# A change to a kernel

A Trainium2 kernel in Tile for eight cores. Each change is traced through the code before it is run; then its result is given, and at the end why.

## The inputs

From the reference program:

~~~python
D_MODEL = 2048
BATCH = 1
SEQ = 256
DEPTH = 2
CHUNK = 64
N_EVEN = (DEPTH + 1) // 2
N_ODD = DEPTH // 2
A_HEADS = 8
A_DK = 128
A_DV = 128
A_WIDTH = A_HEADS * A_DV
B_GROUPS = 8
B_GROUP_DIM = 128
B_WIDTH = B_GROUPS * B_GROUP_DIM
SGU_BLOCK = 128
AB_IN = 4 * A_WIDTH + 2 * B_WIDTH
AB_MIX = A_WIDTH + B_WIDTH
C_HEADS = 32
C_KV_HEADS = 4
C_GROUP = C_HEADS // C_KV_HEADS
HEAD_DIM = 64
WINDOW = 128
WINDOW_CHUNKS = WINDOW // CHUNK
KW = WINDOW_CHUNKS * CHUNK
QKV_DIM = (C_HEADS + 2 * C_KV_HEADS) * HEAD_DIM
ATTN_SCALE = HEAD_DIM ** -0.5
NUM_BUCKETS = 32
MAX_DISTANCE = 128
D_FF = -(-8 * D_MODEL // (3 * 256)) * 256
EPS = 1e-6
kernel_name = "hybrid_hgrn2_sgu_swa_sink_trunk"
_drawn_inputs = setup_float32
def setup_float32(seed: int = 0) -> dict:
    key = jax.random.key(0)
    ks = jax.random.split(key, 17)
    f32 = jnp.float32
    nrm = lambda k, shape, s: jax.random.normal(k, shape, f32) * s
    return {
        "x": nrm(ks[0], (BATCH, SEQ, D_MODEL), 1.0),
        "mix_norm": 1.0 + nrm(ks[1], (DEPTH, D_MODEL), 0.02),
        "ffn_norm": 1.0 + nrm(ks[2], (DEPTH, D_MODEL), 0.02),
        "final_norm": 1.0 + nrm(ks[3], (D_MODEL,), 0.02),
        "w_ab_in": nrm(ks[4], (N_EVEN, D_MODEL, AB_IN), D_MODEL ** -0.5),
        "a_lb_raw": nrm(ks[5], (N_EVEN, A_HEADS * A_DK), 1.0),
        "a_out_norm": 1.0 + nrm(ks[6], (N_EVEN, A_WIDTH), 0.02),
        "b_v_norm": 1.0 + nrm(ks[7], (N_EVEN, B_WIDTH), 0.02),
        "b_spatial_w": nrm(ks[8], (N_EVEN, B_GROUPS, SGU_BLOCK, SGU_BLOCK), SGU_BLOCK ** -0.5),
        "b_spatial_b": 1.0 + nrm(ks[9], (N_EVEN, B_GROUPS, SGU_BLOCK), 0.1),
        "w_ab_out": nrm(ks[10], (N_EVEN, AB_MIX, D_MODEL), AB_MIX ** -0.5),
        "w_qkv": nrm(ks[11], (N_ODD, D_MODEL, QKV_DIM), D_MODEL ** -0.5),
        "c_sinks": nrm(ks[12], (N_ODD, C_HEADS), 0.5),
        "w_c_out": nrm(ks[13], (N_ODD, C_HEADS * HEAD_DIM, D_MODEL), (C_HEADS * HEAD_DIM) ** -0.5),
        "rel_bias": nrm(ks[14], (NUM_BUCKETS, C_HEADS), 0.5),
        "w_ffn_in": nrm(ks[15], (DEPTH, D_MODEL, 2 * D_FF), D_MODEL ** -0.5),
        "w_ffn_out": nrm(ks[16], (DEPTH, D_FF, D_MODEL), D_FF ** -0.5),
    }
def setup_float32(seed=0):
    import zlib
    import numpy as np
    out = dict(_drawn_inputs(seed))
    spreads = {}
    factors = {'mix_norm': 2.891,
     'ffn_norm': 8.621,
     'final_norm': 25.416,
     'a_out_norm': 18.354,
     'b_v_norm': 22.985,
     'c_sinks': 179.03,
     'b_spatial_b': 3.789,
     'rel_bias': 8.0}
    for name, (base, spread) in spreads.items():
        noise = np.random.default_rng([zlib.crc32(name.encode()), seed]).standard_normal(out[name].shape)
        drawn = base * np.exp(spread * noise) if base else spread * noise
        out[name] = __import__('jax').numpy.asarray(drawn.astype(out[name].dtype))
    for name, factor in factors.items():
        out[name] = (out[name] * factor).astype(out[name].dtype)
    return out
def setup_inputs():
    return {k: jnp.asarray(v).astype(jnp.bfloat16) for k, v in setup_float32(0).items()}
~~~

## The kernel

This version passes the check below. Parts that the changes do not touch are left out, as marked.

~~~python
import contextlib
import math
import ml_dtypes
import numpy as np
import concourse.bass as bass
import concourse.tile as tile
from concourse import mybir
BF = mybir.dt.bfloat16
F32 = mybir.dt.float32
ALU = mybir.AluOpType
ACTF = mybir.ActivationFunctionType
AX = mybir.AxisListType
DEP_NOSYNC = mybir.DependencyInfo(mybir.DependencyClass.NoSync, mybir.DependencyReason.DATA)
DEP_SYNC = mybir.DependencyInfo(mybir.DependencyClass.Sync, mybir.DependencyReason.DATA)
D = 2048
FF = 704
EPS = 1e-6
NEG = -1e30
LEVELS = [1, 2, 4, 8, 16, 32, 64]
MAX_WEIGHT_DMAS = 3
def input_shard_spec():
    c = ("core_a", "core_b", "hbm")
    return {
        "ffn_norm": (None, c),
        "final_norm": (c,),
        "a_out_norm": (None, c),
        "b_v_norm": (None, c),
        "b_spatial_w": (None, c, None, None),
        "b_spatial_b": (None, c, None),
        "w_ab_out": (None, None, c),
        "c_sinks": (None, c),
        "w_c_out": (None, None, c),
        "rel_bias": (None, c),
        "w_ffn_out": (None, c, None),
    }
def _bucket(rel):
    n = np.abs(rel)
    nf = np.maximum(n, 1).astype(np.float32)
    large = 8 + (np.log(nf / np.float32(8)) / np.float32(math.log(16)) * np.float32(8)).astype(np.int32)
    large = np.minimum(large, 15)
    return np.where(rel > 0, 16, 0) + np.where(n < 8, n, large)
def _tables():
    bf = ml_dtypes.bfloat16
    eye = np.eye(128, dtype=np.float32)
    s = np.arange(128)[:, None]
    t = np.arange(128)[None, :]
    masks = np.zeros((128, 8, 128), np.float32)
    masks[:, 0] = eye
    for i, m in enumerate(LEVELS):
        masks[:, i + 1] = (s // (2 * m) == t // (2 * m)) & (s % (2 * m) < m) & (t % (2 * m) >= m)
    u = np.arange(320)
    onehot = (np.arange(32)[:, None] == _bucket(127 - u)[None, :]).astype(np.float32)
    return masks.reshape(128, 1024).astype(bf), onehot.astype(bf)
SEM = 160
DMA_ISSUE, DMA_START, DMA_DONE = 390, 1100, 900
SEND_START, SEND_DONE = 600, 700
TABLE_LOAD = 1283
class Base:
    def __init__(self, name, make, tag=None, bufs=1, span=None):
        self.name, self.make, self.tag, self.bufs, self.span = name, make, tag, bufs, span
        self.real = None
        self.writers, self.readers = [], []
        self.uses = 0
    def get(self):
        if self.real is None:
            self.real = self.make()
        return self.real
class Lazy:
    def __init__(self, base, steps=()):
        self.base, self.steps = base, steps
    def _add(self, f):
        return Lazy(self.base, self.steps + (f,))
    def __getitem__(self, key):
        return self._add(lambda a: a[key])
    def rearrange(self, *p, **k):
        return self._add(lambda a: a.rearrange(*p, **k))
    def unsqueeze(self, d):
        return self._add(lambda a: a.unsqueeze(d))
    def to_broadcast(self, sh):
        return self._add(lambda a: a.to_broadcast(sh))
    def get(self):
        a = self.base.get()
        for f in self.steps:
            a = f(a)
        return a
def _get(v):
    if isinstance(v, Lazy):
        return v.get()
    return v
class Op:
    __slots__ = ("eng", "fn", "dur", "kind", "size", "table", "preds", "succs", "first", "touch", "prio", "cls", "end", "start", "npred", "tail", "idx")
class Recorder:
    def __init__(self):
        self.ops = []
        self.cls = 0
        self.tiles = []
    def tile(self, name, make, tag=None, bufs=1, span=None):
        b = Base(name, make, tag, bufs, span)
        if span is not None:
            b.under = [o for o in self.tiles if o.span is not None and o.span[0] < span[1] and span[0] < o.span[1]]
        self.tiles.append(b)
        return Lazy(b)
    def add(self, eng, fn, dur, writes, reads, kind="op", size=0, table=None, after=()):
        op = Op()
        op.eng, op.fn, op.dur, op.kind, op.size, op.table = eng, fn, dur, kind, size, table
        op.cls, op.idx = self.cls, len(self.ops)
        op.preds, op.succs = {}, []
        op.first, op.touch = [], []
        def dep(p, data):
            if p is not op:
                op.preds[p.idx] = op.preds.get(p.idx, False) or data
        for p in after:
            dep(p, False)
        wb, rb = [], []
        for v in reads:
            if isinstance(v, Lazy) and v.base not in rb:
                rb.append(v.base)
        for v in writes:
            if isinstance(v, Lazy) and v.base not in wb:
                wb.append(v.base)
        for b in rb:
            for p in b.writers:
                dep(p, True)
        for b in wb:
            if not b.readers and b.span is not None:
                for o in b.under:
                    for p in o.writers + o.readers:
                        dep(p, True)
            if not b.writers and b.tag is not None:
                op.first.append(b)
            if b.readers:
                for p in b.readers:
                    dep(p, True)
                for p in b.writers:
                    dep(p, False)
                b.writers, b.readers = [op], []
            else:
                for p in b.writers:
                    if p.eng == eng:
                        dep(p, False)
                b.writers.append(op)
        for b in rb:
            if b not in wb:
                b.readers.append(op)
        for b in set(rb + wb):
            b.uses += 1
            op.touch.append(b)
        self.ops.append(op)
        return op
# ... lines 150 to 159 left out
        free = {}
        dma_free = 0.0
        table = None
# ... lines 163 to 233 left out
class Eng:
    def __init__(self, rec, name, eng, base, per):
        self.rec, self.name, self.eng, self.base, self.per = rec, name, eng, base, per
    def __call__(self, n, speed=1.0, table=None, after=(), dur=None, rw=False):
        me = self
        class Call:
# ... lines 240 to 251 left out
                    def fn():
                        getattr(me.eng, method)(*[_get(a) for a in args], **{k: _get(v) for k, v in kw.items()})
# ... lines 254 to 257 left out
def kernel(tc, ins, outs):
# ... lines 259 to 263 left out
    pid = nc.sync.partition_id()
    T = nc.tensor
    rec = Recorder()
    with contextlib.ExitStack() as es:
        cpool = es.enter_context(tc.sbuf_pool(name="const", bufs=1))
        rp = es.enter_context(tc.sbuf_pool(name="recv", bufs=1))
        bpool = es.enter_context(tc.sbuf_pool(name="big", bufs=1))
        apool = es.enter_context(tc.sbuf_pool(name="act", bufs=2))
        pp = es.enter_context(tc.psum_pool(name="ps", bufs=7))
        def bank():
            return rec.tile("bank", lambda: pp.tile([128, 512], F32, name="bank", tag="bank", bufs=7), "bank", 7)
        def bank_bf():
            return rec.tile("bank", lambda: pp.tile([128, 1024], BF, name="bank", tag="bank", bufs=7), "bank", 7)
        def const(shape, dt, name):
            return rec.tile(name, lambda: cpool.tile(shape, dt, name=name))
        def big(shape, dt, name, off):
            size = math.prod(shape[1:]) * (4 if dt == F32 else 2)
            return rec.tile(name, lambda: bpool.tile(shape, dt, name=name, offset=off * 1024), span=(off * 1024, off * 1024 + size))
        def act(shape, dt, name, tag=None, bufs=2):
            tag = tag or name
            return rec.tile(name, lambda: apool.tile(shape, dt, name=name, tag=tag, bufs=bufs), tag, bufs)
        dummy_w = cpool.tile([128, 512], BF, name="dummy_w")
        dummy_b = pp.tile([128, 512], F32, name="dummy_b", tag="dummy", bufs=1)
        def warm(ns):
            for _ in range(int(ns // 262)):
                T.matmul(dummy_b[:], dummy_w[:, 0:128], dummy_w[:], start=True, stop=True)
        wq_list, wq_last, sp_ops = [], [None], []
        def wdma(dst, src, size, throttle=True):
            after = []
            if throttle and len(sp_ops) >= MAX_WEIGHT_DMAS:
                after = [sp_ops[-MAX_WEIGHT_DMAS]]
            def fn():
                i = nc.sync.dma_start(out=_get(dst), in_=src)
                if throttle:
                    if len(wq_list) >= MAX_WEIGHT_DMAS:
                        tc.add_manual_dep(i.ins, wq_list[-MAX_WEIGHT_DMAS].ins.name, DEP_SYNC, reason="throttle")
                    wq_list.append(i)
                if wq_last[0] is not None:
                    tc.add_manual_dep(i.ins, wq_last[0].ins.name, DEP_NOSYNC, reason="order")
                wq_last[0] = i
            o = rec.add("SP", fn, DMA_ISSUE, [dst], [], kind="dma", size=size * 1000)
            for p in after:
                o.preds[p.idx] = True
            if throttle:
                sp_ops.append(o)
            return o
        def mm(out_ap, pairs, n, first=True, last=True, check=False, cost=1.0, after=()):
            def fn():
                o = out_ap.get()
                for i, (l, r) in enumerate(pairs):
                    T.matmul(o, _get(l), _get(r), start=(first and i == 0), stop=(last and i == len(pairs) - 1), skip_group_check=check)
            return rec.add("PE", fn, len(pairs) * max(n * 0.52, 27) * cost, [out_ap], [v for p in pairs for v in p], after=after)
        def tr(items, n=128):
            def fn():
                for o, i, e in items:
                    T.transpose(_get(o), _get(i), _get(e))
            return rec.add("PE", fn, len(items) * 68, [o for o, _, _ in items], [v for _, i, e in items for v in (i, e)])
        recv = {}
        for h in (0, 1):
            for nm, shape, dt in ((f"mixg{h}", [128, 8, 256], BF), (f"xg{h}", [128, 8, 256], BF), (f"xss{h}", [128, 8], F32), (f"yss{h}", [128, 8], F32)):
                recv[nm] = rp.tile(shape, dt, name=nm)
        recv["vss"] = rp.tile([128, 16], F32, name="vss")
        recv_l = {}
        for nm, r in recv.items():
            recv_l[nm] = rec.tile(nm, lambda r=r: r)
        with tc.collective(replica_groups=[list(range(8))], sems=25, shared_outs=[r[:] for r in recv.values()]) as cc:
            sem_i = [0]
            def exchange(name, src, alltoall=False):
                key = name.replace("a2a", "mixg").replace("yg", "xg")
                dst = recv[key]
                def fn():
                    sem = cc.sems[sem_i[0]]
                    sem_i[0] += 1
                    if alltoall:
                        inc = cc.remote_dma_broadcast_einops(dst[:], src.get(), remote_sem=sem, rearrange="R p S f -> S p R f")
                    else:
                        d = dst[:].rearrange("p (r f) -> p r f", r=8) if len(dst.shape) == 2 else dst[:]
                        inc = cc.remote_dma_broadcast_einops(d, src.get(), remote_sem=sem, repeat="R p f -> S p R f")
                    cc.wait_inc(sem, inc, acquire=[dst[:]])
                rec.add("POOL", fn, 60, [recv_l[key]], [src], kind="send", size=1460 if dst.shape[-1] == 256 else 25)
                return recv_l[key]
            V = Eng(rec, "DVE", nc.vector, 70, 1.043)
            S = Eng(rec, "ACT", nc.scalar, 70, 0.834)
            G = Eng(rec, "POOL", nc.gpsimd, 100, 2.0)
            nc.vector.memset(dummy_w[:], 0.0)
            _record(rec, nc, ins, out, const, big, act, bank, bank_bf, wdma, mm, tr, exchange, V, S, G, pid, t_masks, t_onehot)
            E = mybir.EngineType
            with tc.manual_schedule(engines={E.PE, E.Activation, E.DVE, E.Pool}):
                rec.run(warm)
def _record(rec, nc, ins, out, const, big, act, bank, bank_bf, wdma, mm, tr, exchange, V, S, G, pid, t_masks, t_onehot):
    def t1k(name):
        return act([128, 256], F32, name, "t1k", 8)
    def t05(name):
        return act([128, 128], F32, name, "t05", 6)
    rec.cls = 9
# ... lines 359 to 366 left out
    def load_ab(g):
        for kh in (0, 1):
            w = big([128, 8, 128], BF, f"wab{g}{kh}", g * 4 + kh * 2)
            wdma(w[:], wab_src[g][:, kh * 8:kh * 8 + 8, bass.ds(pid * 128, 128)], 1.46)
            for k in range(8):
                wab[g, kh * 8 + k] = w[:, k, :]
# ... lines 373 to 396 left out
    wdma(relb[:], ins["rel_bias"][:, :], .01, False)
    wabo_src = ins["w_ab_out"][0].rearrange("(a s p) n -> p a s n", p=128, a=2)
    wabo = []
    for a in (0, 1):
        w = big([128, 8, 256], BF, f"wabo{a}", 24 + 4 * a)
        wdma(w[:], wabo_src[:, a], 1.58)
        wabo.append(w)
    def load_ffn_in(l, off):
        src = ins["w_ffn_in"][l].rearrange("(k p) (u c) -> u p k c", p=128, u=2)
        a, b = {}, {}
        for u in (0, 1):
            for kh in (0, 1):
                w = big([128, 8, 256], BF, f"wfa{l}{u}{kh}", off + u * 8 + kh * 4)
                wdma(w[:], src[u][:, kh * 8:kh * 8 + 8, bass.ds(pid * FF, 256)], 1.58)
                for k in range(8):
                    for j in (0, 1):
                        a[u, kh * 8 + k, j] = w[:, k, j * 128:j * 128 + 128]
        for kh in range(4):
            ks = slice(kh * 4, kh * 4 + 4)
            w = big([128, 4, 896], BF, f"wfb{l}{kh}", off + 16 + kh * 7)
            wdma(w[:, :, 0:448], src[0][:, ks, bass.ds(pid * FF + 256, 448)], 1.39)
            wdma(w[:, :, 512:896], src[1][:, ks, bass.ds(pid * FF + 256, 384)], 1.19)
            wdma(w[:, :, 448:512], src[1][:, ks, bass.ds(pid * FF + 640, 64)], .37)
            for k in range(4):
                for c in range(7):
                    b[kh * 4 + k, c] = w[:, k, c * 128:c * 128 + 128]
        return a, b
    def load_ffn_out(l, off):
        r = []
        src = ins["w_ffn_out"][l]
        for q in range(4):
            w = big([128, 6, 512], BF, f"wfo{l}{q}", off + 6 * q)
            cs = slice(q * 512, q * 512 + 512)
            wdma(w[:, 0:5, :], src[0:640, cs].rearrange("(k p) n -> p k n", p=128), 1.97)
            wdma(w[0:64, 5, :], src[640:704, cs], .2, False)
            V(512, speed=.5).memset(w[64:128, 5, :], 0.0)
            r.append(w)
        return r
    ones_f = const([128, 128], F32, "ones_f")
    ones_b = const([128, 128], BF, "ones_b")
    eye_b = const([128, 128], BF, "eye_b")
    eye_f = const([128, 128], F32, "eye_f")
    mhalf = const([128, 2], F32, "mhalf")
    warm = const([128, 1], F32, "warm")
    G(0, dur=140).memset(ones_b[:], 1.0)
    G(0, dur=300).affine_select(out=eye_b[:], in_=ones_b[:], pattern=[[-1, 128]], compare_op=ALU.is_equal, fill=0.0, base=0, channel_multiplier=1)
    G(0, dur=140).memset(ones_f[:], 1.0)
    G(0, dur=50).memset(mhalf[:], -0.5)
    S(1, table="softplus").activation(warm[:], ones_f[:, 0:1], ACTF.Softplus)
    V(128).tensor_copy(eye_f[:], eye_b[:])
    kz = []
    for i in (0, 1):
        z = const([128, 256], BF, f"kz{i}")
        G(0, dur=250).memset(z[64 - i * 64:128 - i * 64, :], 0.0)
        kz.append(z)
    wm0 = const([128, 16], F32, "wm0")
    def bcast_diag(r):
        dg = t05("rb_d")
        V(128).tensor_scalar(dg[:], eye_f[:], r[:], None, ALU.mult)
        return dg
    def bcast_mm(dg):
        b_ = bank()
        mm(b_[:, 0:128], [(ones_f[:], dg[:])], 128, cost=4)
        return b_
    def rsqrt_col(ss, scale, n=1):
        m = act([128, n], F32, "rc_m", f"rc_m{n}", 4)
        V(n).tensor_scalar(m[:], ss, scale, EPS, ALU.mult, ALU.add)
        r = act([128, n], F32, "rc_r", f"rc_r{n}", 6)
        G(0, dur=520).tensor_tensor(r[:], m[:], mhalf[:, 0:n], ALU.pow)
        return r
# ... lines 467 to 492 left out
    def proj_feat(g):
        b_ = bank()
        for q in (0, 1):
            mm(b_[:, 0:256].rearrange("p (t f) -> p t f", t=2), [(wab[g, k], hT[:, :, k, :]) for k in range(q * 8, q * 8 + 8)], 256,
               first=q == 0, last=q == 1, check=True)
        return b_
    def proj_tok(g):
        b_ = bank()
        for t in (0, 1):
            mm(b_[:, t * 128:t * 128 + 128], [(hT[:, t, k, :], wab[g, k]) for k in range(16)], 128)
        return b_
    b_ = proj_feat(1)
# ... lines 505 to 507 left out
    S(256, table="softplus").activation(sp[:], pf[:], ACTF.Softplus, scale=-1.0)
    Gc = big([128, 256], F32, "Gc", 127)
    V(256, dur=580).tensor_tensor_scan(Gc[:], ones_f[:, 0:1].to_broadcast([128, 256]), sp[:], 0.0, ALU.mult, ALU.subtract)
    b_ = proj_feat(0)
# ... lines 512 to 516 left out
    LV = [(i, m) for i, m in enumerate(LEVELS + [128])]
    Dh = {}
    Dt = [big([128, 2, 256], F32, f"Dl{i}", 88 + 2 * i) for i in range(4)]
    for i, m in LV:
        E = G if i in (1, 3, 5) else V
# ... lines 522 to 530 left out
    S(256, table="exp", after=[o_e]).activation(kb[:], kd[:], ACTF.Exp, scale=-1.0)
# ... lines 532 to 539 left out
        o_x.append(S(512, table="exp", after=[o_e]).activation(El[c][:], Dt[c][:], ACTF.Exp))
    for i, m in LV:
        ev = El[i // 2][:, i % 2, :].rearrange("p (b s m) -> p b s m", s=2, m=m)
        xv = Xl[i // 2][:, i % 2, :].rearrange("p (b s m) -> p b s m", s=2, m=m)
        E = G if i in (3, 5) else V
        for side, src in ((0, kb), (1, qb)):
# ... lines 546 to 552 left out
        S(128, dur=251, table="gelu", after=[o_g]).activation(gv_[:, t, :], pv[:, t * 128:t * 128 + 128], ACTF.Gelu, scale=rtok[t][:])
# ... lines 554 to 560 left out
        S(128, dur=251).activation(vtok[:, t, :], pi[:, t * 128:t * 128 + 128], ACTF.Copy, scale=rtok[t][:])
# ... lines 562 to 575 left out
    b_ = bank()
# ... lines 577 to 580 left out
    tb = bank_bf()
    tr([(tb[:, 0:128], swr[:], eye_b[:])])
    V(128).tensor_copy(swT[:], tb[:, 0:128])
    G(0, dur=100, rw=True).memset(swT[64:128, 0:64], 0.0)
    tb = bank_bf()
    tr([(tb[:, 0:7], nrB[:], eye_b[0:7, 0:7])])
    nrm = const([128, 7], F32, "nrm")
    V(7).tensor_copy(nrm[:], tb[:, 0:7])
    xo = []
    tb = bank_bf()
    tr([(tb[:, (t * 2 + j) * 128:(t * 2 + j + 1) * 128], xown[:, t, j * 128:j * 128 + 128], eye_b[:]) for t in (0, 1) for j in (0, 1)])
    for t in (0, 1):
        xx = act([128, 2, 128], F32, f"xo{t}")
        V(256).tensor_copy(xx[:], tb[:, t * 256:t * 256 + 256].rearrange("p (j f) -> p j f", j=2))
        xo.append(xx)
    pg = proj_tok(3)
    gr = big([128, 2, 128], F32, "gr", 130)
    for t in (0, 1):
        V(128).tensor_scalar(gr[:, t, :], pg[:, t * 128:t * 128 + 128], rtok[t][:], None, ALU.mult)
    th = t1k("th")
    S(256, table="gelu", after=[o_g]).activation(th[:], gr.rearrange("p t f -> p (t f)"), ACTF.Tanh, scale=0.5)
    gw = big([128, 256], F32, "gw", 131)
    V(256, speed=.5).tensor_scalar(th[:], th[:], 0.5, 0.5, ALU.mult, ALU.add)
    V(256).tensor_tensor(gw[:], th[:], gr.rearrange("p t f -> p (t f)"), ALU.mult)
    b_ = proj_feat(4)
# ... lines 606 to 613 left out
    for t in (0, 1):
        rec.cls = 9 - t
        mx = act([128, 2, 128], BF, "mx")
        b_ = bank()
# ... lines 618 to 627 left out
        tb = bank_bf()
        tr([(tb[:, 0:128], og[:], eye_b[:])])
        S(128, dur=251).activation(mx[:, 0, :], tb[:, 0:128], ACTF.Copy, scale=nrm[:, 6:7])
        vn = act([128, 128], BF, "vn")
        V(128).scalar_tensor_tensor(vn[:], gv_[:, t, :], vr[:, t:t + 1], vnb[:], ALU.mult, ALU.mult)
        b_ = bank()
        mm(b_[:, 0:128], [(ones_b[0:1, :], sbr[:]), (vn[:], swT[:])], 128)
        V(128).tensor_tensor(mx[:, 1, :], b_[:, 0:128], ug[:, t * 128:t * 128 + 128], ALU.mult)
        mixg.append(exchange(f"mixg{t}", mx.rearrange("p a f -> p (a f)")))
    o_mix = rec.ops[-1]
    S(1, table="exp", after=[o_u, o_sq]).activation(warm[:], ones_f[:, 0:1], ACTF.Exp)
    rec.cls = 2
    bias1 = const([128, 4, 192], BF, "bias1")
    bias0 = const([128, 4, 128], BF, "bias0")
    for i in (0, 1):
        b_ = bank()
        for g in range(8):
            items = [(b_[:, 0:384].rearrange("p (h k) -> p h k", h=4)[:, :, o], onehot[:, 191 - i * 96 - o:319 - i * 96 - o]) for o in range(g * 12, g * 12 + 12)]
            def fn(items=items):
                for o, l in items:
                    nc.tensor.matmul(o.get(), l.get(), relb[:].get(), start=True, stop=True)
            rec.add("PE", fn, 12 * 30, [b_], [onehot, relb], after=[o_mix])
        V(384).tensor_copy(bias1[:, :, i * 96:i * 96 + 96], b_[:, 0:384].rearrange("p (h k) -> p h k", h=4))
    V(512, speed=.3).tensor_copy(bias0[:], bias1[:, :, 64:192])
    G(0, dur=250, rw=True).memset(bias0[0:64, :, 64:128], NEG)
    G(0, dur=250, rw=True).memset(bias1[0:64, :, 128:192], NEG)
    G(0, dur=250, rw=True).memset(bias1[64:128, :, 0:64], NEG)
    def residual_send(ps, t, wcol, name, ssname):
        xn = act([128, 2, 128], F32, f"xo{t}")
        V(256).tensor_tensor(xn[:], ps, xo[t][:], ALU.add)
        xw = act([128, 2, 128], BF, "xw")
        for j in (0, 1):
            V(128).tensor_scalar(xw[:, j, :], xn[:, j, :], nrm[:, wcol + j:wcol + j + 1], None, ALU.mult)
        xo[t] = xn
        g = exchange(name, xw.rearrange("p j f -> p (j f)"))
        sq = act([128, 2, 128], BF, "sqx")
        S(256).activation(sq[:], xn[:], ACTF.Square)
        b_ = bank()
        mm(b_[:, 0:1], [(sq[:, j, :], ones_b[:, 0:1]) for j in (0, 1)], 1)
        ssp = act([128, 1], F32, "ssp")
        S(1).copy(ssp[:], b_[:, 0:1])
        sg = exchange(ssname, ssp[:])
        return g, sg
    def out_proj(gath, w, t, wcol):
        b_ = bank()
        for j in (0, 1):
            mm(b_[:, j * 128:j * 128 + 128], [(w(s_, a, j), gath[:, s_, a * 128:a * 128 + 128]) for s_ in range(8) for a in (0, 1)], 128)
        return residual_send(b_[:, 0:256].rearrange("p (j f) -> p j f", j=2), t, wcol, f"xg{t}", f"xss{t}")
    def rstd_bc(sg):
        s_ = act([128, 1], F32, "rb_s")
        V(8).tensor_reduce(s_[:], sg[:], AX.X, ALU.add)
        r = rsqrt_col(s_[:], 1.0 / D)
        b_ = bcast_mm(bcast_diag(r))
        bc = act([128, 128], F32, "rb_b", bufs=4)
        S(128).copy(bc[:], b_[:, 0:128])
        return r, bc
    def ffn(xs, wa, wb, wo, t, token_major):
        g, sg = xs
        chain_cls = rec.cls
        xk = [g[:, k // 2, (k % 2) * 128:(k % 2) * 128 + 128] for k in range(16)]
# ... lines 688 to 690 left out
        def fused(b_, n, kt, parts=128, upart=0, goff=0, uoff=None):
            rec.cls = chain_cls
            w_ = n * 128
            def v3(a):
                return a.rearrange("p (n f) -> p n f", n=n)
            gs, th, us = t1k("gs"), t1k("th"), t1k("us")
            bcb = bc[0:parts].unsqueeze(1).to_broadcast([parts, n, 128])
            V(w_).tensor_tensor(v3(gs[0:parts, 0:w_]), v3(b_[0:parts, goff:goff + w_]), bcb, ALU.mult)
            S(w_, table="exp").activation(th[0:parts, 0:w_], gs[0:parts, 0:w_], ACTF.Tanh, scale=0.5)
            bcu = bc[upart:upart + parts].unsqueeze(1).to_broadcast([parts, n, 128])
            V(w_).scalar_tensor_tensor(v3(us[0:parts, 0:w_]), v3(b_[upart:upart + parts, uoff:uoff + w_]), 0.5, bcu, ALU.mult, ALU.mult)
            V(w_).scalar_tensor_tensor(gs[0:parts, 0:w_], th[0:parts, 0:w_], 1.0, gs[0:parts, 0:w_], ALU.add, ALU.mult)
            V(w_).tensor_tensor(hid[0:parts, kt:kt + n, :].rearrange("p n f -> p (n f)"), gs[0:parts, 0:w_], us[0:parts, 0:w_], ALU.mult)
            rec.cls = chain_cls - 4
        rec.cls = chain_cls - 4
        for bi in (0, 1):
            b_ = bank()
            for u in (0, 1):
                for j in (0, 1):
                    mm(b_[:, (u * 2 + j) * 128:(u * 2 + j + 1) * 128],
                       [((wa[u, k, j] if bi == 0 else wb[k, u * 4 + j]), xk[k]) for k in range(16)], 128)
            fused(b_, 2, bi * 2, goff=0, uoff=256)
        b_ = bank()
        for u in (0, 1):
            mm(b_[:, u * 128:u * 128 + 128], [(wb[k, u * 4 + 2], xk[k]) for k in range(16)], 128)
        fused(b_, 1, 4, goff=0, uoff=128)
        b_ = bank()
        mm(b_[:, 0:128], [(wb[k, 3], xk[k]) for k in range(16)], 128)
        fused(b_, 1, 5, parts=64, upart=64, goff=0, uoff=0)
        send = act([128, 8, 256], BF, "send", bufs=2)
        for q in range(4):
            b_ = bank()
# ... lines 723 to 734 left out
        rec.cls = chain_cls
        return exchange(f"a2a{t}", send[:], alltoall=True)
    rec.cls = 5
    fa0 = load_ffn_in(0, 44)
    fo0 = load_ffn_out(0, 88)
    sinkb = const([128, 4], BF, "sinkb")
    wdma(sinkb[:], ins["c_sinks"][0:1, :].to_broadcast([128, 4]), .06, False)
    finb = const([128, 256], BF, "finb")
    wdma(finb[:], ins["final_norm"][:].unsqueeze(0).to_broadcast([128, 256]), .2, False)
    qkv_src = ins["w_qkv"][0].rearrange("(k p) c -> p k c", p=128)
    wq = []
    for kh in (0, 1):
        w = big([128, 8, 256], BF, f"wq{kh}", 112 + 4 * kh)
        wdma(w[:], qkv_src[:, kh * 8:kh * 8 + 8, bass.ds(pid * 256, 256)], 1.58)
        wq.append(w)
    kvo = (pid // 2) * 64
    wk = big([128, 16, 2, 64], BF, "wk", 120)
    wdma(wk[:, :, 0, :], qkv_src[:, :, bass.ds(kvo + 2048, 64)], 1.46)
    wv = big([128, 16, 64], BF, "wv", 124)
    wdma(wv[:], qkv_src[:, :, bass.ds(kvo + 2304, 64)], 1.46)
    V(1024, speed=.3).tensor_copy(wk[:, :, 1, :], wk[:, :, 0, :])
    wco_src = ins["w_c_out"][0].rearrange("(k p) n -> p k n", p=128)
    wco = []
    for kh in (0, 1):
        w = big([128, 8, 256], BF, f"wco{kh}", 126 + 4 * kh)
        wdma(w[:], wco_src[:, kh * 8:kh * 8 + 8, :], 1.58)
        wco.append(w)
    def stage0(t):
        rec.cls = 9 - t
        return out_proj(mixg[t], lambda s_, a, j: wabo[a][:, s_, j * 128:j * 128 + 128], t, 0)
    xg = [stage0(t) for t in (0, 1)]
    a2a = []
    for t in (0, 1):
        rec.cls = 9 - t
        a2a.append(ffn(xg[t], *fa0, fo0, t, False))
    vtk = []
    def attention(yg, t):
        g, sg = yg
        xk = [g[:, k // 2, (k % 2) * 128:(k % 2) * 128 + 128] for k in range(16)]
# ... lines 774 to 784 left out
        qT = act([128, 2, 128], BF, "qT")
        V(256).scalar_tensor_tensor(qT[:], bq[:, 0:256].rearrange("p (j f) -> p j f", j=2), 0.125,
                                    bc[:].unsqueeze(1).to_broadcast([128, 2, 128]), ALU.mult, ALU.mult)
        vt = act([128, 64], BF, f"vt{t}", bufs=1)
        S(64, dur=200).activation(vt[:], bv[:, 0:64], ACTF.Copy, scale=r[:])
        vtk.append(vt)
        nk = 128 if t == 0 else 192
        bias = bias0 if t == 0 else bias1
        P = act([128, 4, 256], BF, "P", "t2k", 4)
        if t == 1:
            G(0, dur=250).memset(P[:, :, 0:64], 0.0)
        pv0 = 0 if t == 0 else 64
        mx4 = act([128, 4], F32, "mx4")
        lb = []
        for pr in (0, 1):
            b_ = bank()
            lv = b_[:, 0:2 * nk].rearrange("p (h k) -> p h k", h=2)
            mm(b_[:, 0:2 * nk], [(eye_b[:], bias[:, pr * 2:pr * 2 + 2, :].rearrange("p h k -> p (h k)"))], 2 * nk, last=False, check=True)
            for i in (0, 1):
                mm(lv[:, i, :], [(qT[:, pr, :], kz[i][:, t * 64:t * 64 + nk])], nk, first=False, check=True)
            V(2 * nk).tensor_reduce(mx4[:, pr * 2:pr * 2 + 2], lv, AX.X, ALU.max)
            lb.append(lv)
        nm = act([128, 4], F32, "nm")
        V(4).tensor_tensor(nm[:], mx4[:], sinkb[:], ALU.max)
        ng = act([128, 4], F32, "ng")
        V(4).tensor_scalar(ng[:], nm[:], -1.0, None, ALU.mult)
        sm = act([128, 4], F32, "sm")
        V(4).tensor_tensor(sm[:], sinkb[:], nm[:], ALU.subtract)
        den = act([128, 4], F32, "den")
        S(4, table="exp").activation(sm[:], sm[:], ACTF.Exp)
        for h in range(4):
            S(nk + 60, table="exp").activation(P[:, h, pv0:pv0 + nk], lb[h // 2][:, h % 2, :], ACTF.Exp, bias=ng[:, h:h + 1], accum_out=den[:, h:h + 1])
        V(4).tensor_tensor(den[:], den[:], sm[:], ALU.add)
        V(4).reciprocal(den[:], den[:])
        V(4 * nk).tensor_tensor(P[:, :, pv0:pv0 + nk], P[:, :, pv0:pv0 + nk], den[:].unsqueeze(2).to_broadcast([128, 4, nk]), ALU.mult)
        nt = 1 if t == 0 else 2
        tb = bank_bf()
        tr([(tb[:, (h * nt + i) * 128:(h * nt + i + 1) * 128], P[:, h, i * 128:i * 128 + 128], eye_b[:]) for h in range(4) for i in range(nt)])
        PT = act([128, 1024], BF, "PT", "t2k", 4)
        n_ = nt * 512
        S(n_ // 2).copy(PT[:, 0:n_ // 2], tb[:, 0:n_ // 2])
        V(n_ // 2).tensor_copy(PT[:, n_ // 2:n_], tb[:, n_ // 2:n_])
        ob = bank()
        for h in range(4):
            p_ = slice((h % 2) * 64, (h % 2) * 64 + 64)
            mm(ob[p_, (h // 2) * 128:(h // 2) * 128 + 128],
               [((vtk[i] if t == 1 else vtk[0])[:], PT[:, (h * nt + i) * 128:(h * nt + i + 1) * 128]) for i in range(nt)], 128, check=True)
        mx = act([128, 2, 128], BF, "mx")
        S(256).copy(mx.rearrange("p a f -> p (a f)"), ob[:, 0:256])
        return exchange(f"mixg{t}", mx.rearrange("p a f -> p (a f)"))
    fa1 = load_ffn_in(1, 0)
    x1 = []
    for t in (0, 1):
        rec.cls = 9 - t
        b_ = bank()
        mm(b_[:, 0:256], [(eye_b[:], a2a[t][:, r, :]) for r in range(8)], 256)
        yg = residual_send(b_[:, 0:256].rearrange("p (j f) -> p j f", j=2), t, 2, f"yg{t}", f"yss{t}")
        m_ = attention(yg, t)
        x1.append(out_proj(m_, lambda s_, a, j: wco[s_ // 4][:, (s_ % 4) * 2 + a, j * 128:j * 128 + 128], t, 4))
    fo1 = load_ffn_out(1, 44)
    for t in (0, 1):
        rec.cls = 9 - t
        a2 = ffn(x1[t], *fa1, fo1, t, True)
        b_ = bank()
        mm(b_[:, 0:256], [(eye_b[:], a2[:, r, :]) for r in range(8)], 256, last=False, check=True)
        for j in (0, 1):
            mm(b_[:, j * 128:j * 128 + 128], [(xo[t][:, j, :], eye_f[:])], 128, first=False, check=True, cost=4)
        z = act([128, 256], BF, "z")
        V(256).tensor_tensor(z[:], b_[:, 0:256], finb[:], ALU.mult)
        zg = exchange(f"yg{t}", z[:])
        jk = t1k("jk2")
        ssp = act([128, 1], F32, "ssp")
        S(256).activation(jk[:], b_[:, 0:256], ACTF.Square, accum_out=ssp[:])
        sg = exchange(f"yss{t}", ssp[:])
        s_ = act([128, 1], F32, "rb_s")
# ... lines 860 to 862 left out
        V(2048, speed=.27).tensor_scalar(o[:], zg.rearrange("p s f -> p (s f)"), r[:], None, ALU.mult)
        rec.add("SP", lambda t=t, o=o: nc.sync.dma_start(out=out[0, t * 128:t * 128 + 128, :], in_=o.get()), DMA_ISSUE, [], [o], kind="dma", size=1580)
~~~

## The check

Each version is built for the chip and then run in the instruction-level simulator with its race detector on. The run must end, and the outputs must be finite and agree with the reference within bounds. A version can fail by a data race, a semaphore race, a deadlock, NaN or inf, wrong values, a read of memory that it has not written, or a refusal by the build. The simulator fills memory that was never written with NaN and refuses most reads of bytes that still belong to an earlier tile. Tile gives a tile its slot at its first write; tiles of one tag take their slots in the order in which the code first writes them, while other ready work may be reordered; a deadlock over slots is found when the kernel is built.

## Change 1, to the kernel above

~~~diff
--- before.py
+++ after.py
@@ -17,7 +17,7 @@
 EPS = 1e-6
 NEG = -1e30
 LEVELS = [1, 2, 4, 8, 16, 32, 64]
-MAX_WEIGHT_DMAS = 3
+IN_FLIGHT = 3.3
 def input_shard_spec():
     c = ("core_a", "core_b", "hbm")
     return {
@@ -278,7 +278,7 @@
             return rec.tile(name, lambda: cpool.tile(shape, dt, name=name))
         def big(shape, dt, name, off):
             size = math.prod(shape[1:]) * (4 if dt == F32 else 2)
-            return rec.tile(name, lambda: bpool.tile(shape, dt, name=name, offset=off * 1024), span=(off * 1024, off * 1024 + size))
+            return rec.tile(name, lambda: bpool.tile(shape, dt, name=name, offset=int(off * 1024)), span=(int(off * 1024), int(off * 1024) + size))
         def act(shape, dt, name, tag=None, bufs=2):
             tag = tag or name
             return rec.tile(name, lambda: apool.tile(shape, dt, name=name, tag=tag, bufs=bufs), tag, bufs)
@@ -287,25 +287,26 @@
         def warm(ns):
             for _ in range(int(ns // 262)):
                 T.matmul(dummy_b[:], dummy_w[:, 0:128], dummy_w[:], start=True, stop=True)
-        wq_list, wq_last, sp_ops = [], [None], []
+        wq_list, wq_last, sp_ops = {}, [None], []
         def wdma(dst, src, size, throttle=True):
-            after = []
-            if throttle and len(sp_ops) >= MAX_WEIGHT_DMAS:
-                after = [sp_ops[-MAX_WEIGHT_DMAS]]
+            gate, tot = None, size
+            for j in range(len(sp_ops) - 1, -1, -1):
+                tot += sp_ops[j][1]
+                if tot > IN_FLIGHT:
+                    gate = sp_ops[j][0] if throttle else None
+                    break
             def fn():
                 i = nc.sync.dma_start(out=_get(dst), in_=src)
-                if throttle:
-                    if len(wq_list) >= MAX_WEIGHT_DMAS:
-                        tc.add_manual_dep(i.ins, wq_list[-MAX_WEIGHT_DMAS].ins.name, DEP_SYNC, reason="throttle")
-                    wq_list.append(i)
+                if gate is not None:
+                    tc.add_manual_dep(i.ins, wq_list[gate.idx].ins.name, DEP_SYNC, reason="throttle")
+                wq_list[o.idx] = i
                 if wq_last[0] is not None:
                     tc.add_manual_dep(i.ins, wq_last[0].ins.name, DEP_NOSYNC, reason="order")
                 wq_last[0] = i
             o = rec.add("SP", fn, DMA_ISSUE, [dst], [], kind="dma", size=size * 1000)
-            for p in after:
-                o.preds[p.idx] = True
-            if throttle:
-                sp_ops.append(o)
+            if gate is not None:
+                o.preds[gate.idx] = True
+            sp_ops.append((o, size))
             return o
         def mm(out_ap, pairs, n, first=True, last=True, check=False, cost=1.0, after=()):
             def fn():
@@ -399,27 +400,30 @@
     wabo = []
     for a in (0, 1):
         w = big([128, 8, 256], BF, f"wabo{a}", 24 + 4 * a)
-        wdma(w[:], wabo_src[:, a], 1.58)
+        for sh in (0, 4):
+            wdma(w[:, sh:sh + 4, :], wabo_src[:, a, sh:sh + 4], .79)
         wabo.append(w)
     def load_ffn_in(l, off):
         src = ins["w_ffn_in"][l].rearrange("(k p) (u c) -> u p k c", p=128, u=2)
         a, b = {}, {}
-        for u in (0, 1):
-            for kh in (0, 1):
-                w = big([128, 8, 256], BF, f"wfa{l}{u}{kh}", off + u * 8 + kh * 4)
-                wdma(w[:], src[u][:, kh * 8:kh * 8 + 8, bass.ds(pid * FF, 256)], 1.58)
-                for k in range(8):
+        for kh in range(4):
+            for u in (0, 1):
+                w = big([128, 4, 256], BF, f"wfa{l}{u}{kh}", off + u * 8 + kh * 2)
+                wdma(w[:], src[u][:, kh * 4:kh * 4 + 4, bass.ds(pid * FF, 256)], .79)
+                for k in range(4):
                     for j in (0, 1):
-                        a[u, kh * 8 + k, j] = w[:, k, j * 128:j * 128 + 128]
-        for kh in range(4):
-            ks = slice(kh * 4, kh * 4 + 4)
-            w = big([128, 4, 896], BF, f"wfb{l}{kh}", off + 16 + kh * 7)
-            wdma(w[:, :, 0:448], src[0][:, ks, bass.ds(pid * FF + 256, 448)], 1.39)
-            wdma(w[:, :, 512:896], src[1][:, ks, bass.ds(pid * FF + 256, 384)], 1.19)
-            wdma(w[:, :, 448:512], src[1][:, ks, bass.ds(pid * FF + 640, 64)], .37)
-            for k in range(4):
-                for c in range(7):
-                    b[kh * 4 + k, c] = w[:, k, c * 128:c * 128 + 128]
+                        a[u, kh * 4 + k, j] = w[:, k, j * 128:j * 128 + 128]
+        for kh in range(8):
+            w = big([128, 2, 896], BF, f"wfb{l}{kh}", off + 16 + kh * 3.5)
+            ks = slice(kh * 2, kh * 2 + 2)
+            wdma(w[:, :, 0:448], src[0][:, ks, bass.ds(pid * FF + 256, 448)], .7)
+            wdma(w[:, :, 512:896], src[1][:, ks, bass.ds(pid * FF + 256, 384)], .6)
+            wdma(w[:, :, 448:512], src[1][:, ks, bass.ds(pid * FF + 640, 64)], .18)
+            for k in range(2):
+                for c in range(3):
+                    for u in (0, 1):
+                        b[kh * 2 + k, u, c] = w[:, k, u * 512 + c * 128:u * 512 + c * 128 + 128]
+                b[kh * 2 + k, 3] = w[:, k, 384:512]
         return a, b
     def load_ffn_out(l, off):
         r = []
@@ -427,8 +431,10 @@
         for q in range(4):
             w = big([128, 6, 512], BF, f"wfo{l}{q}", off + 6 * q)
             cs = slice(q * 512, q * 512 + 512)
-            wdma(w[:, 0:5, :], src[0:640, cs].rearrange("(k p) n -> p k n", p=128), 1.97)
-            wdma(w[0:64, 5, :], src[640:704, cs], .2, False)
+            ks = src[0:640, cs].rearrange("(k p) n -> p k n", p=128)
+            wdma(w[:, 0:3, :], ks[:, 0:3, :], 1.18)
+            wdma(w[:, 3:5, :], ks[:, 3:5, :], .79)
+            wdma(w[0:64, 5, :], src[640:704, cs], .2)
             V(512, speed=.5).memset(w[64:128, 5, :], 0.0)
             r.append(w)
         return r
@@ -590,9 +596,11 @@
     tb = bank_bf()
     tr([(tb[:, (t * 2 + j) * 128:(t * 2 + j + 1) * 128], xown[:, t, j * 128:j * 128 + 128], eye_b[:]) for t in (0, 1) for j in (0, 1)])
     for t in (0, 1):
-        xx = act([128, 2, 128], F32, f"xo{t}")
-        V(256).tensor_copy(xx[:], tb[:, t * 256:t * 256 + 256].rearrange("p (j f) -> p j f", j=2))
-        xo.append(xx)
+        xo.append([])
+        for j in (0, 1):
+            xx = act([128, 128], F32, f"xo{t}{j}")
+            V(128).tensor_copy(xx[:], tb[:, (t * 2 + j) * 128:(t * 2 + j) * 128 + 128])
+            xo[t].append(xx)
     pg = proj_tok(3)
     gr = big([128, 2, 128], F32, "gr", 130)
     for t in (0, 1):
@@ -637,8 +645,8 @@
     o_mix = rec.ops[-1]
     S(1, table="exp", after=[o_u, o_sq]).activation(warm[:], ones_f[:, 0:1], ACTF.Exp)
     rec.cls = 2
-    bias1 = const([128, 4, 192], BF, "bias1")
-    bias0 = const([128, 4, 128], BF, "bias0")
+    bias1 = const([128, 4, 193], BF, "bias1")
+    bias0 = const([128, 4, 129], BF, "bias0")
     for i in (0, 1):
         b_ = bank()
         for g in range(8):
@@ -648,31 +656,41 @@
                     nc.tensor.matmul(o.get(), l.get(), relb[:].get(), start=True, stop=True)
             rec.add("PE", fn, 12 * 30, [b_], [onehot, relb], after=[o_mix])
         V(384).tensor_copy(bias1[:, :, i * 96:i * 96 + 96], b_[:, 0:384].rearrange("p (h k) -> p h k", h=4))
-    V(512, speed=.3).tensor_copy(bias0[:], bias1[:, :, 64:192])
+    sinkb = const([128, 4], BF, "sinkb")
+    wdma(sinkb[:], ins["c_sinks"][0:1, :].to_broadcast([128, 4]), .06, False)
+    V(4).tensor_copy(bias1[:, :, 192:193], sinkb[:].unsqueeze(2))
+    V(516, speed=.5).tensor_copy(bias0[:], bias1[:, :, 64:193])
     G(0, dur=250, rw=True).memset(bias0[0:64, :, 64:128], NEG)
     G(0, dur=250, rw=True).memset(bias1[0:64, :, 128:192], NEG)
     G(0, dur=250, rw=True).memset(bias1[64:128, :, 0:64], NEG)
     def residual_send(ps, t, wcol, name, ssname):
-        xn = act([128, 2, 128], F32, f"xo{t}")
-        V(256).tensor_tensor(xn[:], ps, xo[t][:], ALU.add)
+        xn = []
         xw = act([128, 2, 128], BF, "xw")
         for j in (0, 1):
-            V(128).tensor_scalar(xw[:, j, :], xn[:, j, :], nrm[:, wcol + j:wcol + j + 1], None, ALU.mult)
+            x_ = act([128, 128], F32, f"xo{t}{j}")
+            V(128).tensor_tensor(x_[:], ps[j], xo[t][j][:], ALU.add)
+            V(128).tensor_scalar(xw[:, j, :], x_[:], nrm[:, wcol + j:wcol + j + 1], None, ALU.mult)
+            xn.append(x_)
         xo[t] = xn
         g = exchange(name, xw.rearrange("p j f -> p (j f)"))
-        sq = act([128, 2, 128], BF, "sqx")
-        S(256).activation(sq[:], xn[:], ACTF.Square)
-        b_ = bank()
-        mm(b_[:, 0:1], [(sq[:, j, :], ones_b[:, 0:1]) for j in (0, 1)], 1)
+        b_ = bank()
+        for j in (0, 1):
+            sq = act([128, 128], BF, "sqx", bufs=4)
+            S(128).activation(sq[:], xn[j][:], ACTF.Square)
+            mm(b_[:, 0:1], [(sq[:], ones_b[:, 0:1])], 1, first=j == 0, last=j == 1)
         ssp = act([128, 1], F32, "ssp")
         S(1).copy(ssp[:], b_[:, 0:1])
         sg = exchange(ssname, ssp[:])
         return g, sg
     def out_proj(gath, w, t, wcol):
-        b_ = bank()
+        ps = []
         for j in (0, 1):
-            mm(b_[:, j * 128:j * 128 + 128], [(w(s_, a, j), gath[:, s_, a * 128:a * 128 + 128]) for s_ in range(8) for a in (0, 1)], 128)
-        return residual_send(b_[:, 0:256].rearrange("p (j f) -> p j f", j=2), t, wcol, f"xg{t}", f"xss{t}")
+            b_ = bank()
+            for q in (0, 4):
+                mm(b_[:, 0:128], [(w(s_, a, j), gath[:, s_, a * 128:a * 128 + 128]) for s_ in range(q, q + 4) for a in (0, 1)], 128,
+                   first=q == 0, last=q == 4)
+            ps.append(b_[:, 0:128])
+        return residual_send(ps, t, wcol, f"xg{t}", f"xss{t}")
     def rstd_bc(sg):
         s_ = act([128, 1], F32, "rb_s")
         V(8).tensor_reduce(s_[:], sg[:], AX.X, ALU.add)
@@ -703,19 +721,21 @@
             V(w_).tensor_tensor(hid[0:parts, kt:kt + n, :].rearrange("p n f -> p (n f)"), gs[0:parts, 0:w_], us[0:parts, 0:w_], ALU.mult)
             rec.cls = chain_cls - 4
         rec.cls = chain_cls - 4
+        def mm2(o, w):
+            for q in (0, 8):
+                mm(o, [(w(k), xk[k]) for k in range(q, q + 8)], 128, first=q == 0, last=q == 8)
         for bi in (0, 1):
             b_ = bank()
             for u in (0, 1):
                 for j in (0, 1):
-                    mm(b_[:, (u * 2 + j) * 128:(u * 2 + j + 1) * 128],
-                       [((wa[u, k, j] if bi == 0 else wb[k, u * 4 + j]), xk[k]) for k in range(16)], 128)
+                    mm2(b_[:, (u * 2 + j) * 128:(u * 2 + j + 1) * 128], lambda k: wa[u, k, j] if bi == 0 else wb[k, u, j])
             fused(b_, 2, bi * 2, goff=0, uoff=256)
         b_ = bank()
         for u in (0, 1):
-            mm(b_[:, u * 128:u * 128 + 128], [(wb[k, u * 4 + 2], xk[k]) for k in range(16)], 128)
+            mm2(b_[:, u * 128:u * 128 + 128], lambda k: wb[k, u, 2])
         fused(b_, 1, 4, goff=0, uoff=128)
         b_ = bank()
-        mm(b_[:, 0:128], [(wb[k, 3], xk[k]) for k in range(16)], 128)
+        mm2(b_[:, 0:128], lambda k: wb[k, 3])
         fused(b_, 1, 5, parts=64, upart=64, goff=0, uoff=0)
         send = act([128, 8, 256], BF, "send", bufs=2)
         for q in range(4):
@@ -737,27 +757,29 @@
     rec.cls = 5
     fa0 = load_ffn_in(0, 44)
     fo0 = load_ffn_out(0, 88)
-    sinkb = const([128, 4], BF, "sinkb")
-    wdma(sinkb[:], ins["c_sinks"][0:1, :].to_broadcast([128, 4]), .06, False)
     finb = const([128, 256], BF, "finb")
     wdma(finb[:], ins["final_norm"][:].unsqueeze(0).to_broadcast([128, 256]), .2, False)
     qkv_src = ins["w_qkv"][0].rearrange("(k p) c -> p k c", p=128)
     wq = []
     for kh in (0, 1):
         w = big([128, 8, 256], BF, f"wq{kh}", 112 + 4 * kh)
-        wdma(w[:], qkv_src[:, kh * 8:kh * 8 + 8, bass.ds(pid * 256, 256)], 1.58)
+        for i in (0, 4):
+            wdma(w[:, i:i + 4, :], qkv_src[:, kh * 8 + i:kh * 8 + i + 4, bass.ds(pid * 256, 256)], .79)
         wq.append(w)
     kvo = (pid // 2) * 64
     wk = big([128, 16, 2, 64], BF, "wk", 120)
-    wdma(wk[:, :, 0, :], qkv_src[:, :, bass.ds(kvo + 2048, 64)], 1.46)
+    for i in (0, 8):
+        wdma(wk[:, i:i + 8, 0, :], qkv_src[:, i:i + 8, bass.ds(kvo + 2048, 64)], .73)
     wv = big([128, 16, 64], BF, "wv", 124)
-    wdma(wv[:], qkv_src[:, :, bass.ds(kvo + 2304, 64)], 1.46)
+    for i in (0, 8):
+        wdma(wv[:, i:i + 8, :], qkv_src[:, i:i + 8, bass.ds(kvo + 2304, 64)], .73)
     V(1024, speed=.3).tensor_copy(wk[:, :, 1, :], wk[:, :, 0, :])
     wco_src = ins["w_c_out"][0].rearrange("(k p) n -> p k n", p=128)
     wco = []
     for kh in (0, 1):
         w = big([128, 8, 256], BF, f"wco{kh}", 126 + 4 * kh)
-        wdma(w[:], wco_src[:, kh * 8:kh * 8 + 8, :], 1.58)
+        for i in (0, 4):
+            wdma(w[:, i:i + 4, :], wco_src[:, kh * 8 + i:kh * 8 + i + 4, :], .79)
         wco.append(w)
     def stage0(t):
         rec.cls = 9 - t
@@ -789,56 +811,55 @@
         S(64, dur=200).activation(vt[:], bv[:, 0:64], ACTF.Copy, scale=r[:])
         vtk.append(vt)
         nk = 128 if t == 0 else 192
+        n1 = nk + 1
         bias = bias0 if t == 0 else bias1
-        P = act([128, 4, 256], BF, "P", "t2k", 4)
-        if t == 1:
-            G(0, dur=250).memset(P[:, :, 0:64], 0.0)
+        nt = 1 if t == 0 else 2
         pv0 = 0 if t == 0 else 64
-        mx4 = act([128, 4], F32, "mx4")
-        lb = []
+        mx = act([128, 2, 128], BF, "mx")
         for pr in (0, 1):
+            P = act([128, 2, 260], BF, "P", "P", 4)
+            if t == 1:
+                G(0, dur=200).memset(P[:, :, 0:64], 0.0)
             b_ = bank()
-            lv = b_[:, 0:2 * nk].rearrange("p (h k) -> p h k", h=2)
-            mm(b_[:, 0:2 * nk], [(eye_b[:], bias[:, pr * 2:pr * 2 + 2, :].rearrange("p h k -> p (h k)"))], 2 * nk, last=False, check=True)
+            lv = b_[:, 0:2 * n1].rearrange("p (h k) -> p h k", h=2)
+            mm(b_[:, 0:2 * n1], [(eye_b[:], bias[:, pr * 2:pr * 2 + 2, :].rearrange("p h k -> p (h k)"))], 2 * n1, last=False, check=True)
             for i in (0, 1):
-                mm(lv[:, i, :], [(qT[:, pr, :], kz[i][:, t * 64:t * 64 + nk])], nk, first=False, check=True)
-            V(2 * nk).tensor_reduce(mx4[:, pr * 2:pr * 2 + 2], lv, AX.X, ALU.max)
-            lb.append(lv)
-        nm = act([128, 4], F32, "nm")
-        V(4).tensor_tensor(nm[:], mx4[:], sinkb[:], ALU.max)
-        ng = act([128, 4], F32, "ng")
-        V(4).tensor_scalar(ng[:], nm[:], -1.0, None, ALU.mult)
-        sm = act([128, 4], F32, "sm")
-        V(4).tensor_tensor(sm[:], sinkb[:], nm[:], ALU.subtract)
-        den = act([128, 4], F32, "den")
-        S(4, table="exp").activation(sm[:], sm[:], ACTF.Exp)
-        for h in range(4):
-            S(nk + 60, table="exp").activation(P[:, h, pv0:pv0 + nk], lb[h // 2][:, h % 2, :], ACTF.Exp, bias=ng[:, h:h + 1], accum_out=den[:, h:h + 1])
-        V(4).tensor_tensor(den[:], den[:], sm[:], ALU.add)
-        V(4).reciprocal(den[:], den[:])
-        V(4 * nk).tensor_tensor(P[:, :, pv0:pv0 + nk], P[:, :, pv0:pv0 + nk], den[:].unsqueeze(2).to_broadcast([128, 4, nk]), ALU.mult)
-        nt = 1 if t == 0 else 2
-        tb = bank_bf()
-        tr([(tb[:, (h * nt + i) * 128:(h * nt + i + 1) * 128], P[:, h, i * 128:i * 128 + 128], eye_b[:]) for h in range(4) for i in range(nt)])
-        PT = act([128, 1024], BF, "PT", "t2k", 4)
-        n_ = nt * 512
-        S(n_ // 2).copy(PT[:, 0:n_ // 2], tb[:, 0:n_ // 2])
-        V(n_ // 2).tensor_copy(PT[:, n_ // 2:n_], tb[:, n_ // 2:n_])
-        ob = bank()
-        for h in range(4):
-            p_ = slice((h % 2) * 64, (h % 2) * 64 + 64)
-            mm(ob[p_, (h // 2) * 128:(h // 2) * 128 + 128],
-               [((vtk[i] if t == 1 else vtk[0])[:], PT[:, (h * nt + i) * 128:(h * nt + i + 1) * 128]) for i in range(nt)], 128, check=True)
-        mx = act([128, 2, 128], BF, "mx")
-        S(256).copy(mx.rearrange("p a f -> p (a f)"), ob[:, 0:256])
+                mm(lv[:, i, 0:nk], [(qT[:, pr, :], kz[i][:, t * 64:t * 64 + nk])], nk, first=False, check=True)
+            ng = act([128, 2], F32, "ng", bufs=4)
+            V(2 * n1).tensor_reduce(ng[:], lv, AX.X, ALU.max, negate=True)
+            den = act([128, 2], F32, "den", bufs=4)
+            for i in (0, 1):
+                S(n1 + 60, table="exp").activation(P[:, i, pv0:pv0 + n1], lv[:, i, :], ACTF.Exp, bias=ng[:, i:i + 1], accum_out=den[:, i:i + 1])
+            V(2).reciprocal(den[:], den[:])
+            for i in (0, 1):
+                V(nk, speed=.27).tensor_scalar(P[:, i, pv0:pv0 + nk], P[:, i, pv0:pv0 + nk], den[:, i:i + 1], None, ALU.mult)
+            tb = bank_bf()
+            tr([(tb[:, (i * nt + c) * 128:(i * nt + c + 1) * 128], P[:, i, c * 128:c * 128 + 128], eye_b[:]) for i in (0, 1) for c in range(nt)])
+            PT = act([128, 512], BF, "PT", "PT", 4)
+            n_ = nt * 256
+            if pr == 0:
+                V(n_).tensor_copy(PT[:, 0:n_], tb[:, 0:n_])
+            else:
+                S(n_).copy(PT[:, 0:n_], tb[:, 0:n_])
+            ob = bank()
+            for i in (0, 1):
+                p_ = slice(i * 64, i * 64 + 64)
+                mm(ob[p_, 0:128], [((vtk[c] if t == 1 else vtk[0])[:], PT[:, (i * nt + c) * 128:(i * nt + c + 1) * 128]) for c in range(nt)], 128, check=True)
+            if pr == 0:
+                V(128).tensor_copy(mx[:, pr, :], ob[:, 0:128])
+            else:
+                S(128).copy(mx[:, pr, :], ob[:, 0:128])
         return exchange(f"mixg{t}", mx.rearrange("p a f -> p (a f)"))
     fa1 = load_ffn_in(1, 0)
     x1 = []
     for t in (0, 1):
         rec.cls = 9 - t
-        b_ = bank()
-        mm(b_[:, 0:256], [(eye_b[:], a2a[t][:, r, :]) for r in range(8)], 256)
-        yg = residual_send(b_[:, 0:256].rearrange("p (j f) -> p j f", j=2), t, 2, f"yg{t}", f"yss{t}")
+        ps = []
+        for j in (0, 1):
+            b_ = bank()
+            mm(b_[:, 0:128], [(eye_b[:], a2a[t][:, r, j * 128:j * 128 + 128]) for r in range(8)], 128)
+            ps.append(b_[:, 0:128])
+        yg = residual_send(ps, t, 2, f"yg{t}", f"yss{t}")
         m_ = attention(yg, t)
         x1.append(out_proj(m_, lambda s_, a, j: wco[s_ // 4][:, (s_ % 4) * 2 + a, j * 128:j * 128 + 128], t, 4))
     fo1 = load_ffn_out(1, 44)
@@ -848,7 +869,7 @@
         b_ = bank()
         mm(b_[:, 0:256], [(eye_b[:], a2[:, r, :]) for r in range(8)], 256, last=False, check=True)
         for j in (0, 1):
-            mm(b_[:, j * 128:j * 128 + 128], [(xo[t][:, j, :], eye_f[:])], 128, first=False, check=True, cost=4)
+            mm(b_[:, j * 128:j * 128 + 128], [(xo[t][j][:], eye_f[:])], 128, first=False, check=True, cost=4)
         z = act([128, 256], BF, "z")
         V(256).tensor_tensor(z[:], b_[:, 0:256], finb[:], ALU.mult)
         zg = exchange(f"yg{t}", z[:])
~~~

### Trace

1. Hunks in order.
 - `MAX_WEIGHT_DMAS` becomes the size budget `IN_FLIGHT = 3.3`.
 - `big` takes fractional KiB through `int(off * 1024)`.
 - `wdma` gates by summed sizes; `wq_list` is a dict keyed by op index.
 - `wabo`, `wfa`, `wfb`, `wfo`, `wq`, `wk`, `wv`, `wco` load in smaller DMAs; `wfa`/`wfb` become smaller tiles; `wb` keys change.
 - `xo[t]` becomes a list of two [128,128] F32 tiles, tags `xo{t}{j}`.
 - `bias1`/`bias0` gain a sink column (193, 129 wide); `sinkb` moves up.
 - `residual_send` and `out_proj` work per `j`, with two banks; `sqx` has 4 buffers.
 - `mm2` splits the FFN accumulations.
 - Attention runs per pair `pr`, the sink folded into the softmax; new tags `P`, `PT`.
 - The a2a sum uses two banks; the final matmul reads `xo[t][j]`.

2. `wdma`: can `wq_list[gate.idx]` be missing? For three .79 loads before a fourth, tot runs .79, 1.58, 2.37, 3.16, so there is no gate; one more element gives 3.95 > 3.3 and that op is the gate. `o.preds[gate.idx] = True` makes the gate a predecessor, and every `fn`, throttled or not, executes `wq_list[o.idx] = i`. `o` is bound before `fn` runs. The gate is always an earlier record, so no cycle arises from it. Data readiness does not rest on the gate, since the page on Tile states that it derives RAW, WAR and WAW waits from the accesses.

3. Offsets. `wfa`: 4·256·2 = 2048 bytes at off+u·8+kh·2; u=1, kh=3 ends at off+16. `wfb`: 2·896·2 = 3584 bytes = 3.5 KiB at off+16+3.5·kh; kh=7 ends at off+44. With off=44 that ends at 88, where `fo0` starts. With off=0 the tile kh=2 spans 23 to 26.5 KiB, crossing the `wab` end at 24 and `wabo0`. The span is in bytes, so `b.under` lists both, and their readers (projections, `stage0`) are recorded before `fa1`. No overlap is left unordered.

4. Keys. Before, `wb[k, u*4+c]` was column u·512+c·128; now `b[kh * 2 + k, u, c]` is the same for c in 0..2. `b[.., 3]` is 384:512: 64 gate columns and 64 up columns, as before. `kh*2+k` covers 0..15; `a[u, kh*4+k, j]` likewise. Each tile's columns 0:448, 448:512 and 512:896 are all loaded.

5. The other split loads: `wabo_src[:, a, sh:sh+4]` is [128,4,256] into `w[:, sh:sh+4, :]`, for sh 0 and 4. `wfo` covers 0:3, 3:5 and row block 5, whose upper half is the memset. `wq`, `wco`, `wk`, `wv` halves cover 8, 8, 16 and 16 blocks. The `wk` copy reads both halves, and both DMAs are writers of that base. All bytes are written.

6. `mm2`: could a second group's `start` land between the halves of the first? The Trainium skill's PSUM page says `first_mm` clears written-bits of the whole bank over the quadrants, so A(q=0), B(q=0), A(q=8) would lose half of A. In `rec.add`, an op writing a bank without readers runs `if p.eng == eng: dep(p, False)` for every writer. The four regions of the bi=0 bank therefore keep record order: q=0, q=8 of one region, then the next. The first region's bits are cleared only after its last addition. The lambdas are evaluated inside the list at call time, so `u`, `j`, `bi` are current. How `run` honours an order-only predecessor is left out; it is a predecessor in `preds`.

7. `out_proj`: per j, q=0 covers sources 0..3 and q=4 covers 4..7, start on the first and stop on the last; 16 pairs in all. The `sq` sum: j=0 starts, j=1 stops, one column, one bank. Interleaved work on other banks does not touch these bits. The split groups use `check=False`, but each group's two ops have the identical output and nothing opens another group in that bank between them.

8. Bank slots, 7. In `residual_send` banks live are ps0, ps1 and the sum bank. ps0 is read by a DVE add which needs only `xo[t][0]`, so its release depends on no later bank. In attention the order is logits, tb, ob per `pr`; logits are freed by Exp before tb is needed. No tile's last reader needs a bank seven places later, so no slot cycle appears.

9. `xo{t}{j}` with 2 buffers: generation 0 copied, 1 after `stage0`, 2 after FFN 0, 3 after attention. Generation 2 needs the slot of 0, whose last reader is the add making 1. The final matmul reads generation 3. `sqx` 4×256 bytes equals 2×512; `xo` totals 4096 bytes both ways. `P` 4×1056 (1040 padded to a multiple of 32) and `PT` 4×1024 sum to 8320 against 8192 for `t2k`; if left-out lines also use `t2k`, the total cannot be formed.

10. Sink column. `bias1[:, :, 0:192]` comes from two DVE copies, column 192 from `sinkb[:].unsqueeze(2)`, shape [128,4,1], after its DMA. `bias0` copies 64:193, 129 wide, so its column 128 is the sink. The NEG memsets touch 64:128 of `bias0` and 128:192, 0:64 of `bias1`, never the sink. `bias0` is copied before `bias1` is masked: the copy makes itself a reader, and the memsets depend on readers.

11. Logits, t=1: 2·193 = 386 columns, 1544 bytes, inside one bank and under 512. The eye matmul starts all 386; the two QK matmuls add to `lv[:, i, 0:nk]`, columns 0:192 and 193:385. Column 192 of each head keeps the sink, with no stop-flagged matmul over it. Does that matter? The PSUM page says `last_mm` has no observable effect, and these calls pass `check=True`. The sink is bf16 at input and crosses the identity exactly.

12. Softmax. `tensor_reduce(ng, lv, max, negate=True)` gives one value per head, [128,2], the negated maximum including the sink, replacing `nm` and `ng`. That `negate` acts on the result is its evident purpose; the Trainium skill does not say. Exp writes `P[:, i, 64:257]`, under 260, and `accum_out` sums 193 terms including exp(sink−max): the former `den + sm`. The maximum term contributes 1, so the reciprocal is finite with large sinks. An all-sink row gives zeros.

13. Reads of `P`: t=1 transposes 0:128 and 128:256; memset 0:64 and Exp 64:257 cover them; 64:256 is scaled. t=0 reads 0:128, written 0:129. `tb` holds (i·nt+c)·128 up to 512; `PT` copies 256 or 512, exactly what the value matmuls read. `ob` halves lie on partitions 0:64 and 64:128, different quadrants, so their `start` flags do not clear each other. h = 2·pr+i lands at `mx[:, pr, :]`, as formerly at h//2. GpSimd touches only SBUF here.

14. `mx` is written by DVE and ACT in disjoint halves from different `ob` banks; the exchange reads the base and depends on both. The a2a sum covers both `j`, 8 ranks each; the final matmul takes `xo[t][j][:]`, [128,128]. `sinkb` has no remaining later reader in the printed code.

15. Weighing: no fault follows from the printed lines. The riskiest new access is the split accumulation in a shared bank in `mm2`, closed by the same-engine writer dependency `dep(p, False)`. Remaining doubt lies in `negate` and the builder's group check on split groups. The forecast is a pass.

Verdict before the run: it passes the check (chance of passing: 80 in 100).

### Result

The version passed the check.

## Why change 1 passed

A near version was refused by the build:

~~~text
AssertionError: matmul: the stationary operand (lhsT) lowers to [[1792, 128], [448, 2], [1, 64]], which must be a [K, M] pattern with exactly one free dimension (got 3 dims including the partition dim); slice or rearrange lhsT so its free dims merge (the compiler back end: "RHS AP can only have one free dimension")
~~~

From that version to this one:

~~~diff
--- before.py
+++ after.py
@@ -415,12 +415,14 @@
                         a[u, kh * 4 + k, j] = w[:, k, j * 128:j * 128 + 128]
         for kh in range(8):
-            w = big([128, 2, 2, 448], BF, f"wfb{l}{kh}", off + 16 + kh * 3.5)
-            for u in (0, 1):
-                wdma(w[:, :, u, :], src[u][:, kh * 2:kh * 2 + 2, bass.ds(pid * FF + 256, 448)], .7)
+            w = big([128, 2, 896], BF, f"wfb{l}{kh}", off + 16 + kh * 3.5)
+            ks = slice(kh * 2, kh * 2 + 2)
+            wdma(w[:, :, 0:448], src[0][:, ks, bass.ds(pid * FF + 256, 448)], .7)
+            wdma(w[:, :, 512:896], src[1][:, ks, bass.ds(pid * FF + 256, 384)], .6)
+            wdma(w[:, :, 448:512], src[1][:, ks, bass.ds(pid * FF + 640, 64)], .18)
             for k in range(2):
                 for c in range(3):
                     for u in (0, 1):
-                        b[kh * 2 + k, u, c] = w[:, k, u, c * 128:c * 128 + 128]
-                b[kh * 2 + k, 3] = w[:, k, :, 384:448]
+                        b[kh * 2 + k, u, c] = w[:, k, u * 512 + c * 128:u * 512 + c * 128 + 128]
+                b[kh * 2 + k, 3] = w[:, k, 384:512]
         return a, b
     def load_ffn_out(l, off):
~~~

The easiest place to break was the mixed FFN column block, where the last 64 gate columns and the last 64 up columns form one stationary operand for `mm2(b_[:, 0:128], lambda k: wb[k, 3])`.

The near version stored `w` as `[128, 2, 2, 448]` and took `w[:, k, :, 384:448]`. That is two runs of 64 elements, 448 apart. It lowers to `[[1792, 128], [448, 2], [1, 64]]`, exactly the pattern the message prints. The deciding rule comes from that message: lhsT must have exactly one free dimension.

This version keeps `w` as `[128, 2, 896]`. It loads up columns from `pid * FF + 640` into 448:512, directly behind the gate's 0:448, and the other 384 up columns into 512:896. `b[kh * 2 + k, 3] = w[:, k, 384:512]` is then one run of 128 elements. The row is still 2·896 = 1792 elements.

The values stay right as well: 384:448 is gate, 448:512 is up, as `fused(b_, 1, 5, parts=64, upart=64, goff=0, uoff=0)` expects. The other up slices start at 512 + 128c, for c from 0 to 2. The kernel before the change already took `w[:, k, 384:512]` for this block, through its c = 3 slice.

On a chip. No chip run of this version is shown, and a pass in the simulator leaves that open.

The trace in hindsight. The forecast was right. Step 4 came nearest: it established that `384:512` holds 64 gate and 64 up columns and that all 896 columns are loaded. It did not test whether the stationary operand has a single free dimension, the rule the near version broke, so that risk was closed only in passing. Step 6 rested on left-out lines of `run`. Step 10 accounts for the masks on `bias1` through its reader, but `bias0` has no reader before its memset; there the order rests on `rw=True`, whose handling is left out. The result settles two open doubts in this build and simulator: `negate=True` gave values within the check, and split groups were accepted.

To carry over. When a weight tile is re-laid out and two column ranges feed one matmul as lhsT, write out the slice's step and count pairs and check that the free dimensions merge into one, as well as that the columns are the right ones.
